# A change to a kernel

A Trainium2 kernel in Tile. Each change is traced through the code before it is run; then its result is given, and at the end why.

## The inputs

From the reference program:

~~~python
D_MODEL = 2048
BATCH = 1
SEQ = 256
DEPTH = 2
D_MIX = D_MODEL
GROUP_W = D_MIX // 4
LRU_W = GROUP_W
LRU_BLOCKS = 8
LRU_BLOCK_W = LRU_W // LRU_BLOCKS
LRU_CONV = 4
LRU_C = 8.0
ATT_HEADS = 8
ATT_KV_HEADS = 2
ATT_GROUP = ATT_HEADS // ATT_KV_HEADS
ATT_HEAD_DIM = GROUP_W // ATT_HEADS
ROPE_AXIS = ATT_HEAD_DIM // 2
ROPE_THETA = 10000.0
Q_BLOCK = 128
GRID_W = 64
HY_W = GROUP_W
HY_CONV = 3
HY_ORDER = 2
HY_BANDS = 8
HY_EMB = 2 * HY_BANDS + 1
HY_FFN = 64
HY_TARGET = 1e-2
HY_FAST_DECAY = 0.3
HY_SLOW_DECAY = 1.5
ML_HEADS = 4
ML_HEAD_DIM = GROUP_W // ML_HEADS
ML_CHUNK = 128
D_FF = -(-8 * D_MODEL // 768) * 256
EPS = 1e-6
IN_SIZES = (LRU_W, LRU_W, ATT_HEADS * ATT_HEAD_DIM, ATT_KV_HEADS * ATT_HEAD_DIM, ATT_KV_HEADS * ATT_HEAD_DIM, 3 * HY_W, GROUP_W, GROUP_W, GROUP_W, GROUP_W, 4 * ML_HEADS)
D_IN = sum(IN_SIZES)
kernel_name = 'hybrid_parallel_group_encoder'
~~~

The reference program's inputs, by name, type and shape:

~~~text
x: float32 [1, 256, 2048]
c: float32 [1, 2048]
w_in: float32 [2, 2048, 5392]
b_in: float32 [2, 5392]
w_out: float32 [2, 2048, 2048]
norm_mix_g: float32 [2, 2048]
norm_ffn_g: float32 [2, 2048]
ada_w: float32 [2, 2048, 12288]
ada_b: float32 [2, 12288]
lru_conv_w: float32 [2, 4, 512]
lru_conv_b: float32 [2, 512]
lru_wa: float32 [2, 2, 8, 64, 64]
lru_ba: float32 [2, 2, 512]
lru_wx: float32 [2, 2, 8, 64, 64]
lru_bx: float32 [2, 2, 512]
lru_lambda: float32 [2, 2, 512]
att_q_norm_g: float32 [2, 64]
att_k_norm_g: float32 [2, 64]
hy_conv_w: float32 [2, 3, 1536]
hy_conv_b: float32 [2, 1536]
hy_w1: float32 [2, 17, 64]
hy_b1: float32 [2, 64]
hy_w2: float32 [2, 64, 64]
hy_b2: float32 [2, 64]
hy_w3: float32 [2, 64, 2048]
hy_sin_freq: float32 [2, 64]
hy_decay: float32 [2, 2048]
hy_skip: float32 [2, 2, 512]
ml_norm_g: float32 [2, 512]
ffn_w1: float32 [2, 2048, 5632]
ffn_w3: float32 [2, 2048, 5632]
ffn_w2: float32 [2, 5632, 2048]
final_g: float32 [2048]
~~~

## The kernel

This version passes the check below. Parts that the changes do not touch are left out, as marked.

~~~python
import math
from contextlib import ExitStack
import numpy as np
import concourse.bacc as bacc
import concourse.bass as bass
import concourse.tile as tile
from concourse import mybir
from concourse.bass_utils import run_bass_kernel_spmd
F32 = mybir.dt.float32
F32R = mybir.dt.float32r
AF = mybir.ActivationFunctionType
ALU = mybir.AluOpType
AX = mybir.AxisListType
PSUM = bass.MemoryType.PSUM
P = 128
DEPTH = 2
D = 2048
T = 256
KT = D // P
DFF = 5632
FB = DFF // P
EPS = 1e-6
PARTS = ((0, 15), (15, 30), (30, 44))
BIG = 1e30
_W = dict(b_in=43, nmix=16, nffn=16, ada_b=96, lcw=16, lcb=4, lba=8, lbx=8, lam=8, qg=1, kg=1,
          hcw=36, hcb=12, skip=8, mlg=4, hb1=1, hb2=1, hsf=1, fin=16)
COL = {}
# ... lines 28 to 31 left out
NPAR = _o
_A_X, _A_G, _B_Q, _B_K, _B_V, _C_U, _D_Q, _D_K, _D_V, _D_O, _GATES = (
    0, 512, 1024, 1536, 1664, 1792, 3328, 3840, 4352, 4864, 5376)
def _in_columns():
    c = np.arange(P)
    blocks = []
    for half in range(2):
        for part in range(3):
            for i in range(2):
                blocks.append(_C_U + part * 512 + (half * 2 + i) * P + c)
    for base in (_D_Q, _D_K, _D_V):
        blocks += [base + i * P + c for i in range(4)]
    for i in range(4):
        blocks.append(np.concatenate([_B_Q + 64 * i + np.arange(64), _B_Q + 64 * (i + 4) + np.arange(64)]))
    blocks += [_B_K + c, _B_V + c]
    blocks += [_A_X + i * P + c for i in range(4)]
# ... lines 48 to 50 left out
IN_BLOCKS = _in_columns()
GATE_ROWS = np.concatenate([np.arange(4), 32 + np.arange(4), 64 + np.arange(4), 96 + np.arange(4)])
GATE_COLS = np.concatenate([_GATES + np.arange(4), _GATES + 8 + np.arange(4),
                            _GATES + 4 + np.arange(4), _GATES + 12 + np.arange(4)])
def _out_rows():
    r = [1024 + np.arange(1024)]
    for i in range(4):
        r += [512 + 64 * i + np.arange(64), 512 + 64 * (i + 4) + np.arange(64)]
    return np.concatenate(r + [np.arange(512)])
OUT_ROWS = _out_rows()
def _constants():
    f = np.float32
    c = {}
    c["ident"] = np.eye(P, dtype=f)
    misc = np.zeros((P, 16), f)
    misc[:, 0] = 1.0
# ... lines 67 to 84 left out
    col = np.tile(np.arange(64, dtype=f), T // 64)
# ... lines 86 to 114 left out
    fwd[:, T] = alt
    dft = np.zeros((P, 5, 512))
    for tt in range(2):
        dft[:, tt] = fwd[tt * P:(tt + 1) * P]
        dft[:, 2, tt * T:(tt + 1) * T] = var[tt * P:(tt + 1) * P].reshape(P, T)
    g = np.zeros((512, T))
    g[:T] = 2.0 * np.cos(w).T / 512.0
# ... lines 122 to 124 left out
    for i in range(2):
        dft[:, 3 + i, :T] = g[i * P:(i + 1) * P]
        dft[:, 3 + i, T:] = g[T + i * P:T + (i + 1) * P]
    c["dft"] = dft.astype(f)
    bands = np.linspace(1e-4, 7, 8, dtype=f)
    ang = (f(2.0 * math.pi) * pos / f(T))[:, None] * bands
# ... lines 131 to 133 left out
def _layout(i):
    a = {k: np.asarray(v) for k, v in i.items()}
    o = {}
    o["xT"] = a["x"][0].T.reshape(KT, P, T).transpose(1, 0, 2)
    o["c"] = a["c"]
    win = a["w_in"]
    sel = win[:, :, IN_BLOCKS.reshape(-1)].reshape(DEPTH, KT, P, 21, 256)
    o["w_in"] = sel.transpose(0, 3, 2, 1, 4)
    gate = np.zeros((DEPTH, D, P), win.dtype)
    gate[:, :, GATE_ROWS] = win[:, :, GATE_COLS]
    o["w_gate"] = gate.reshape(DEPTH, KT, P, P).transpose(0, 2, 1, 3)
    o["w_out"] = a["w_out"][:, OUT_ROWS].reshape(DEPTH, KT, P, 8, 256).transpose(0, 3, 2, 1, 4)
    w13 = np.stack([a["ffn_w1"], a["ffn_w3"]], axis=2).reshape(DEPTH, KT, P, 2, FB, P)
    o["w13"] = w13.transpose(0, 4, 2, 1, 3, 5).reshape(DEPTH, FB, P, KT, 256)
    o["w2"] = a["ffn_w2"].reshape(DEPTH, FB, P, 8, 256).transpose(0, 3, 2, 1, 4)
    o["ada"] = a["ada_w"].transpose(0, 2, 1).reshape(DEPTH, 96, P, D)
    def cols(v):
        return v.reshape(-1, P).T
    par = np.zeros((P, DEPTH, NPAR), np.float32)
    for l in range(DEPTH):
        def put(name, v):
            par[:v.shape[0], l, COL[name]:COL[name] + v.shape[1]] = v
# ... lines 156 to 158 left out
        put("b_in", b.T)
        put("nmix", cols(a["norm_mix_g"][l]))
        put("nffn", cols(a["norm_ffn_g"][l]))
        put("ada_b", cols(a["ada_b"][l]))
        put("lcw", cols(a["lru_conv_w"][l]))
        put("lcb", cols(a["lru_conv_b"][l]))
        put("lba", cols(a["lru_ba"][l]))
        put("lbx", cols(a["lru_bx"][l]))
        put("lam", cols(a["lru_lambda"][l]))
        put("qg", np.tile(a["att_q_norm_g"][l], 2)[:, None])
        put("kg", np.tile(a["att_k_norm_g"][l], 2)[:, None])
        put("hcw", cols(a["hy_conv_w"][l]))
        put("hcb", cols(a["hy_conv_b"][l]))
        put("skip", cols(a["hy_skip"][l]))
        put("mlg", cols(a["ml_norm_g"][l]))
        put("hb1", a["hy_b1"][l][:, None])
        put("hb2", a["hy_b2"][l][:, None])
        put("hsf", a["hy_sin_freq"][l][:, None])
        put("fin", cols(a["final_g"]))
    o["par"] = par
    lg = np.zeros((DEPTH, P, 2, 2, 4, P), np.float32)
    for k, name in enumerate(("lru_wa", "lru_wx")):
        w = a[name]
        for b in range(8):
            h = 64 * (b % 2)
            lg[:, h:h + 64, k, :, b // 2, h:h + 64] = w[:, :, b].transpose(0, 2, 1, 3)
    o["lru_w"] = lg.reshape(DEPTH, P, 16 * P)
    o["hy_w1"] = a["hy_w1"]
    o["hy_w2"] = a["hy_w2"]
    o["hy_w3"] = a["hy_w3"]
    o["hy_decay"] = a["hy_decay"]
    for k, v in _constants().items():
        o["k_" + k] = v
    return {k: np.ascontiguousarray(v) for k, v in o.items()}
LEAD, OUT_LEAD = 3, 5
class Lazy:
    def __init__(self, n, make):
        self.n, self.make, self.made = n, make, []
    def __len__(self):
        return self.n
    def __getitem__(self, k):
        while len(self.made) <= k:
            self.made.append(self.make(len(self.made)))
        return self.made[k]
class Net:
    NRAW, NHL, NADA = 5, 3, 2
    BUFS = dict(h=16, y=16, p=8, s=11, e=5)
    TAGS = dict(h="h", hw="h", dec="h", w3="h", pl="h",
                dft="y", spec="y", sl="y", yc="y", yd="y", yb="y", ya="y", g="y", lr="y", li="y", ad="p",
                p="p",
                he="s", hz="s", vt="s", hn="s", mask="s", gs="s", bs="s", ve="s", ht="s", hd="s",
                rope="s", perm="s", avt="s", aq="s", lw="s", xc="s", lh="s", lb="s",
                hsq="e", hs="e", ta="e", tb="e", me="e", pe="e", pt="e", lt="e")
    def __init__(self, ctx, tc, d):
        self.tc, self.nc, self.d = tc, tc.nc, d
        self.n = 0
        self.last = None
        e = ctx.enter_context
        self.cp = e(tc.tile_pool(name="cp", bufs=1))
        self.wp = e(tc.tile_pool(name="wp", bufs=self.NHL))
        self.sp = e(tc.tile_pool(name="sp", bufs=1))
        self.tp = e(tc.tile_pool(name="tp", bufs=5))
        self.yp = e(tc.tile_pool(name="yp", bufs=12))
        self.pa = e(tc.tile_pool(name="pa", bufs=3, space=PSUM))
        self.pm = e(tc.tile_pool(name="pm", bufs=5, space=PSUM))
        nc = self.nc
        self.par = self.cp.tile([P, DEPTH, NPAR], F32, name="par")
        nc.sync.dma_start(self.par, d["par"])
        self.ident = self.cp.tile([P, P], F32, name="ident")
        nc.sync.dma_start(self.ident, d["k_ident"])
        self.misc = self.cp.tile([P, 16], F32, name="misc")
        nc.sync.dma_start(self.misc, d["k_misc"])
        self.one = self.misc[:, 0:1]
    def nm(self, s):
        self.n += 1
        return f"{s}_{self.n}"
    def slot(self, s, dt=F32):
        tag = self.TAGS[s]
        return self.sp.tile([P, 512], dt, tag=tag, name=self.nm(s), bufs=self.BUFS[tag])
    def tmp(self, s, tag="tmp"):
        return self.tp.tile([P, T], F32, tag=tag, name=self.nm(s))
    def mtmp(self, s):
        return self.tmp(s, "mtmp")
    def tiny(self, n, s="v", tag="tiny"):
        t = self.yp.tile([P, 20], F32, tag=tag, name=self.nm(s))
        return t[:, :n]
    def bank(self, s="m"):
        return self.pm.tile([P, 512], F32, tag="m", name=self.nm(s))
    def pc(self, l, name, i=0, n=1):
        c = COL[name] + i
        return self.par[:, l, c:c + n]
    def load(self, dst, src):
        if self.last is None:
            self.nc.sync.dma_start(dst, src)
        else:
            with self.tc.issue_after(self.last):
                self.nc.sync.dma_start(dst, src)
    def weights(self, items):
        self.items = items
        self.n_dma = self.n_split = self.n_use = 0
        self.raw, self.hl = {}, {}
    def _load(self):
        ap, n = self.items[self.n_dma]
        t = self.wp.tile([P, 1024], F32, tag="raw", name=self.nm("raw"), bufs=self.NRAW)
        self.last = self.nc.sync.dma_start(t[:, :n], ap).ins
        self.raw[self.n_dma] = t
        self.n_dma += 1
    def _split(self):
        k = self.n_split
        n = self.items[k][1]
        t = self.raw.pop(k)
        with self.tc.high_priority(offset=1500):
            hi = self.wp.tile([P, 1024], F32R, tag="hi", name=self.nm("hi"))
            lo = self.wp.tile([P, 1024], F32R, tag="lo", name=self.nm("lo"))
            self.nc.scalar.activation(hi[:, :n], t[:, :n], AF.Copy)
            self.nc.vector.tensor_tensor(lo[:, :n], t[:, :n], hi[:, :n].bitcast(F32), ALU.subtract)
        self.hl[k] = (hi, lo)
        self.n_split += 1
    def next_weights(self):
        k = self.n_use
        while self.n_dma < min(len(self.items), k + self.NRAW):
            self._load()
        while self.n_split < min(len(self.items), k + self.NHL):
            self._split()
        self.n_use += 1
        return self.hl.pop(k)
    def abank(self):
        return self.pa.tile([P, 512], F32, tag="a", name=self.nm("a"))
    def product(self, banks, acts, m):
        mm = self.nc.tensor.matmul
        nk = len(acts)
        per = 8 // m
        for done in range(0, nk, per):
            use = [acts[done + i] for i in range(min(per, nk - done))]
            for ps in banks:
                hi, lo = self.next_weights()
                for i, a in enumerate(use):
                    for b in range(m):
                        o = ps[:, b * T:(b + 1) * T]
                        c = slice((i * m + b) * P, (i * m + b + 1) * P)
                        first = done + i == 0
                        last = done + i == nk - 1
                        mm(o, hi[:, c], a[:, :T], start=first and b == 0, stop=False, skip_group_check=True)
                        mm(o, hi[:, c], a[:, T:], start=False, stop=False, skip_group_check=True)
                        mm(o, lo[:, c], a[:, :T], start=False, stop=last, skip_group_check=True)
    def products(self, n, lead, acts):
        banks = [self.abank() if i < 3 else self.bank("a") for i in range(lead)]
        self.product(banks, acts, 2)
        yield from banks
        for _ in range(n - lead):
            ps = self.abank()
            self.product([ps], acts, 2)
            yield ps
    def split(self, dst, src):
        self.nc.scalar.activation(dst[:, :T], src, AF.Copy)
        self.nc.vector.tensor_tensor(dst[:, T:], src, dst[:, :T].bitcast(F32), ALU.subtract)
    def ada_init(self, order):
        nc = self.nc
        self.cb = self.cp.tile([P, D], F32, name="cb")
        nc.sync.dma_start(self.cb, self.d["c"].to_broadcast([P, D]))
        nc.scalar.activation(self.cb, self.cb, AF.Silu)
        self.mod = [self.cp.tile([P, 96], F32, name=f"mod{l}") for l in range(DEPTH)]
        self.acc = [self.cp.tile([P, 96, 2], F32, name=f"acc{l}") for l in range(DEPTH)]
        self.ada_items = [(l, b, h) for l, b in order for h in range(2)]
        self.ada_at = 0
        self.part = self.cp.tile([P, 32, 2], F32, name="part")
        self.ada_left = 0.0
    def ada(self, n, wide=False):
        nc = self.nc
        self.ada_left += n
        while self.ada_left >= 0.999 and self.ada_at < len(self.ada_items):
            self.ada_left -= 1
            l, b, h = self.ada_items[self.ada_at]
            self.ada_at += 1
            if wide and self.ada_at % 3:
                for q in range(2):
                    c = slice(h * 1024 + q * 512, h * 1024 + q * 512 + 512)
                    t = self.slot("ad")
                    self.load(t, self.d["ada"][l, b, :, c])
                    nc.vector.scalar_tensor_tensor(t, t, 1.0, self.cb[:, c], ALU.mult, ALU.mult,
                                                   accum_out=self.part[:, b, q:q + 1])
                nc.vector.tensor_tensor(self.acc[l][:, b, h:h + 1], self.part[:, b, 0:1], self.part[:, b, 1:2], ALU.add)
                if h == 1:
                    self.ada_sum(l, b)
                continue
            t = self.wp.tile([P, 1024], F32, tag="ada", name=self.nm("ada"), bufs=self.NADA)
            self.load(t, self.d["ada"][l, b, :, h * 1024:(h + 1) * 1024])
            nc.vector.scalar_tensor_tensor(t, t, 1.0, self.cb[:, h * 1024:(h + 1) * 1024], ALU.mult, ALU.mult,
                                           accum_out=self.acc[l][:, b, h:h + 1])
            if h == 1:
                self.ada_sum(l, b)
    def ada_sum(self, l, b):
        self.nc.vector.scalar_tensor_tensor(self.mod[l][:, b:b + 1], self.acc[l][:, b, 0:1], self.acc[l][:, b, 1:2],
                                            self.pc(l, "ada_b", b), ALU.add, ALU.add)
    def modc(self, l, j, k=0, n=1):
        return self.mod[l][:, j * 16 + k:j * 16 + k + n]
    def rsqrt(self, v, n):
        nc = self.nc
        r, a = self.tiny(n, "r"), self.tiny(n, "a")
        nc.scalar.activation(a, v, AF.Sqrt)
        nc.vector.reciprocal(r, a)
        b, c = self.tiny(n, "b"), self.tiny(n, "c")
        nc.vector.tensor_tensor(b, r, r, ALU.mult)
        nc.vector.scalar_tensor_tensor(b, b, -0.5, v, ALU.mult, ALU.mult)
        nc.vector.scalar_tensor_tensor(c, b, 1.5, r, ALU.add, ALU.mult)
        return c
    def square(self, k):
        nc = self.nc
        if k == 0:
            self.sq = self.cp.tile([P, T], F32, tag="sq", name=self.nm("sq"))
            nc.scalar.activation(self.sq, self.x[0], AF.Square)
            self.sqs = [self.sq]
            return
        t = self.tmp("sq")
        nc.scalar.activation(t, self.x[k], AF.Square)
        if k < KT - 2:
            nc.gpsimd.tensor_tensor(self.sq, self.sq, t, ALU.add)
        else:
            self.sqs.append(t)
    def rstd(self):
        nc = self.nc
        ps = self.bank("ss")
        for n, sq in enumerate(self.sqs):
            for tt in range(2):
                nc.tensor.matmul(ps[:, tt:tt + 1], sq[:, tt * P:(tt + 1) * P], self.one, start=n + tt == 0, stop=n == 2,
                                 skip_group_check=True)
        v, r = self.tiny(2), self.tiny(2)
        nc.vector.tensor_scalar(v, ps[:, :2], 1.0 / D, EPS, ALU.mult, ALU.add)
        nc.gpsimd.tensor_tensor(r, v, self.misc[:, 6:8], ALU.pow)
        pb = self.bank("rb")
        for tt in range(2):
            nc.tensor.transpose(pb[:, tt * P:(tt + 1) * P], r[:, tt:tt + 1].to_broadcast([P, P]), self.ident)
        return pb[:, :T]
    def norm(self, l, gname, jsh, jsc):
        nc = self.nc
        rb = self.rstd()
        def make(k):
            if self.first:
                self.ada(4, wide=True)
                self.first = k < KT - 1
            g = self.tiny(1, "g", "tinyn")
            nc.vector.scalar_tensor_tensor(g, self.modc(l, jsc, k), 1.0, self.pc(l, gname, k), ALU.add, ALU.mult)
            t = self.tmp("h")
            nc.vector.scalar_tensor_tensor(t, self.x[k], g, rb, ALU.mult, ALU.mult)
            h = self.slot("h", F32R)
            sh = self.modc(l, jsh, k)
            nc.scalar.activation(h[:, :T], t, AF.Identity, bias=sh)
            nc.vector.scalar_tensor_tensor(h[:, T:], t, sh, h[:, :T].bitcast(F32), ALU.add, ALU.subtract)
            return h
        return Lazy(KT, make)
    def dft(self):
        k = []
        for i in range(5):
            t = self.slot("dft")
            self.load(t, self.d["k_dft"][:, i])
            k.append(t)
        return k
    def sine(self, ps, b, sf):
        nc = self.nc
        z, n = self.mtmp("z"), self.mtmp("n")
        hi = float(np.float32(2 * math.pi))
        lo = float(2 * math.pi - np.float64(np.float32(2 * math.pi)))
        magic = 1.5 * 2.0 ** 23
        q = slice(0, 64)
        nc.vector.tensor_scalar(z[q], ps, b[q], sf[q], ALU.add, ALU.mult)
        nc.vector.tensor_scalar(n[q], z[q], 1.0 / (2 * math.pi), magic, ALU.mult, ALU.add)
        nc.vector.tensor_scalar(n[q], n[q], magic, None, ALU.subtract)
        nc.vector.scalar_tensor_tensor(z[q], n[q], -hi, z[q], ALU.mult, ALU.add)
        nc.vector.scalar_tensor_tensor(z[q], n[q], -lo, z[q], ALU.mult, ALU.add)
        nc.vector.tensor_scalar(z[q], z[q], 3.1415925, -3.1415925, ALU.min, ALU.max)
        h = self.mtmp("sin")
        nc.scalar.activation(h[q], z[q], AF.Sin)
        return h
    def spectra(self):
        nc, d = self.nc, self.d
        ft = self.mtmp("feat")
        nc.sync.dma_start(ft[:17, :], d["k_feat"])
        w, dc, w3 = [], [], {}
        for l in range(DEPTH):
            w.append(self.slot("hw"))
            nc.sync.dma_start(w[l][:17, 0:64], d["hy_w1"][l])
            nc.sync.dma_start(w[l][:64, 64:128], d["hy_w2"][l])
        for l in range(DEPTH):
            dc.append(self.slot("dec"))
            nc.sync.dma_start(dc[l][:4, :], d["hy_decay"][l].rearrange("(q c) -> q c", q=4))
            nc.scalar.activation(dc[l][:4, :], dc[l][:4, :], AF.Abs)
            for q in range(4):
                w3[l, q] = self.slot("w3")
                nc.sync.dma_start(w3[l, q][:64, :], d["hy_w3"][l, :, q * 512:(q + 1) * 512])
        dft = self.dft()
        h = [ft[:17, :]] * DEPTH
        for c, n, b in ((0, 17, "hb1"), (64, 64, "hb2")):
            for l in range(DEPTH):
                ps = self.bank()
                nc.tensor.matmul(ps[:64, :T], w[l][:n, c:c + 64], h[l], start=True, stop=True)
                h[l] = self.sine(ps[:64, :T], self.pc(l, b), self.pc(l, "hsf"))[:64, :]
        self.kept = nc.dram_tensor("spectra", (DEPTH, 2, 2, 3, P, 512), F32, kind="Internal").ap()
        self.rs = [[None, None] for _ in range(DEPTH)]
        for l in range(DEPTH):
            both = [self.spectrum(l, o, dft, h[l], w3, dc[l]) for o in range(2)]
            while both:
                both = [g for g in both if next(g, self) is not self]
    def spectrum(self, l, o, dft, h2, w3, dc):
        nc = self.nc
        hs = {}
        sq = self.slot("hsq")
        for dr in range(2):
            q = o * 2 + dr
            dec = self.bank()
            nc.tensor.matmul(dec, self.ident[:4, q:q + 1].to_broadcast([4, P]), dc[:4, :], start=True, stop=True)
            yield
            for tt in range(2):
                ps = self.bank()
                nc.tensor.matmul(ps, h2[:, tt * P:(tt + 1) * P], w3[l, q][:64, :], start=True, stop=True)
                e = self.slot("he")
                nc.scalar.activation(e, dec, AF.Exp, scale=self.misc[:, 4 + tt:5 + tt])
                nc.vector.tensor_tensor(e, ps, e, ALU.mult)
                hs[dr, tt] = e
                if dr == 0 and tt == 0:
                    nc.scalar.activation(sq, e, AF.Square)
                else:
                    s = self.slot("hs")
                    nc.scalar.activation(s, e, AF.Square)
                    nc.gpsimd.tensor_tensor(sq, sq, s, ALU.add)
                yield
        pl, mi = {}, {}
        for tt in range(2):
            f, b = hs[0, tt], hs[1, tt]
            m, mn = self.misc[:, 3 - 3 * tt:4 - 3 * tt], self.misc[:, 8 + tt:9 + tt]
            pl[tt], mi[tt] = self.slot("pl"), b
            nc.vector.scalar_tensor_tensor(pl[tt], b, m, f, ALU.mult, ALU.add)
            nc.vector.scalar_tensor_tensor(b, b, mn, f, ALU.mult, ALU.add)
            yield
        def tf(cols, src, tiles):
            ps = self.bank()
            for tt in range(2):
                nc.tensor.matmul(ps, cols(tt), src[tt], start=tt == 0, stop=tt == 1)
            for k, c in tiles:
                for hf in range(2):
                    if (k, hf) not in sl:
                        sl[k, hf] = self.slot("sl")
                    nc.scalar.activation(sl[k, hf][:, c * T:(c + 1) * T], ps[:, hf * T:(hf + 1) * T], AF.Copy)
        sl = {}
        tf(lambda tt: dft[tt][:, 0:P], pl, [(0, 0)])
        yield
        tf(lambda tt: dft[2][:, tt * T:tt * T + P], mi, [(0, 1), (1, 0)])
        yield
        tf(lambda tt: dft[2][:, tt * T + P:tt * T + T], pl, [(1, 1)])
        yield
        tf(lambda tt: dft[tt][:, P:2 * P], pl, [(2, 0)])
        yield
        tf(lambda tt: dft[tt][:, 3 * P:4 * P], mi, [(2, 1)])
        for (k, hf), t in sl.items():
            nc.scalar.dma_start(self.kept[l, hf, o, k], t)
        ps = self.bank()
        for ci in range(4):
            nc.tensor.matmul(ps[:, ci:ci + 1], sq[:, ci * P:(ci + 1) * P], self.one, start=True, stop=True)
        v = self.tiny(4)
        nc.vector.tensor_scalar(v, ps[:, :4], EPS, None, ALU.add)
        self.rs[l][o] = self.rsqrt(v, 4)
        yield
    def spectra_of(self, l, hf):
        s = []
        for o in range(2):
            s.append([self.slot("spec") for _ in range(3)])
            for k in range(3):
                self.load(s[o][k], self.kept[l, hf, o, k])
        return s
    def taps(self, src, dst, w, b, left):
        nc = self.nc
        nc.scalar.activation(dst, src, AF.Identity, bias=b, scale=w[left])
        for j, wj in enumerate(w):
            s = left - j
            if s > 0:
                nc.vector.scalar_tensor_tensor(dst[:, s:], src[:, :T - s], wj, dst[:, s:], ALU.mult, ALU.add)
            elif s < 0:
                nc.vector.scalar_tensor_tensor(dst[:, :s], src[:, -s:], wj, dst[:, :s], ALU.mult, ALU.add)
    def hyena(self, l, hf, pv, dft, spec, rs):
        nc = self.nc
        z = []
        for part in range(3):
            dst = self.slot("hz")
            for ci in range(2):
                ch = part * 4 + hf * 2 + ci
                self.taps(pv[part][:, ci * T:(ci + 1) * T], dst[:, ci * T:(ci + 1) * T],
                          [self.pc(l, "hcw", j * 12 + ch) for j in range(3)], self.pc(l, "hcb", ch), 1)
            z.append(dst)
        cur = z[0]
        for o in range(2):
            pt = self.bank()
            for tt in range(2):
                for ci in range(2):
                    nc.tensor.transpose(pt[:, tt * T + ci * P:tt * T + (ci + 1) * P],
                                        cur[:, ci * T + tt * P:ci * T + (tt + 1) * P], self.ident)
            vt = self.slot("vt")
            nc.scalar.activation(vt, pt, AF.Copy)
            ys = []
            for i in range(2):
                pu = self.bank()
                for c, base in ((0, 0), (1, 2)):
                    for tt in range(2):
                        nc.tensor.matmul(pu[:, c * T:(c + 1) * T], dft[tt][:, (base + i) * P:(base + i + 1) * P],
                                         vt[:, tt * T:(tt + 1) * T], start=tt == 0, stop=tt == 1)
                ta, tb = self.slot("ta"), self.slot("tb")
# ... lines 563 to 570 left out
                nc.gpsimd.tensor_tensor(tb[:, :T], tb[:, :T], tb[:, T:], ALU.add)
                ys.append((ta, tb))
            py = self.bank()
            nxt = self.slot("hn")
            for ci in range(2):
                o_ = py[:, ci * T:(ci + 1) * T]
                for i in range(2):
                    for c in range(2):
                        nc.tensor.matmul(o_, ys[i][c][:, ci * P:(ci + 1) * P],
                                         dft[3 + i][:, c * T:(c + 1) * T], start=(i, c) == (0, 0), stop=(i, c) == (1, 1))
                n_ = nxt[:, ci * T:(ci + 1) * T]
                nc.scalar.activation(n_, cur[:, ci * T:(ci + 1) * T], AF.Copy, scale=self.pc(l, "skip", o * 4 + hf * 2 + ci))
# ... lines 583 to 587 left out
        for ci in range(2):
            y = self.slot("yc", F32R)
            self.split(y, cur[:, ci * T:(ci + 1) * T])
            out.append(y)
        return out
    def attention(self, l, pq, pkv):
# ... lines 594 to 600 left out
        for tt in range(2):
            nc.tensor.transpose(pt[:, tt * P:(tt + 1) * P], pkv[:, T + tt * P:T + (tt + 1) * P], self.ident)
        vt = self.slot("avt")
        nc.scalar.activation(vt[:, :T], pt[:, :T], AF.Copy)
        ps = self.bank()
        for i in range(5):
            sq = self.mtmp("asq")
            nc.scalar.activation(sq, src[i], AF.Square)
            for tt in range(2):
                c = tt * 10 + i * 2
                nc.tensor.matmul(ps[:, c:c + 2], sq[:, tt * P:(tt + 1) * P], self.misc[:, 1:3], start=True, stop=True)
        v = self.tiny(20)
        nc.vector.tensor_scalar(v, ps[:, :20], 1.0 / 64, EPS, ALU.mult, ALU.add)
        r = self.rsqrt(v, 20)
        ps = self.bank()
        for tt in range(2):
            nc.tensor.transpose(ps[:10, tt * P:(tt + 1) * P], r[:, tt * 10:tt * 10 + 10], self.ident)
        rt = self.mtmp("rt")
        nc.scalar.activation(rt[:10, :], ps[:10, :T], AF.Copy)
        rot = []
        for i in (4, 0, 1, 2, 3):
            pb = self.bank()
            nc.tensor.matmul(pb[:, :T], perm[(i + 1) // 4][:10, (i + 1) % 4 * P:((i + 1) % 4 + 1) * P], rt[:10, :],
                             start=True, stop=True)
            q, a = self.slot("aq"), self.mtmp("aa")
            nc.vector.scalar_tensor_tensor(q[:, :T], src[i], self.pc(l, "kg" if i == 4 else "qg"), pb[:, :T],
                                           ALU.mult, ALU.mult)
            pr = self.bank()
            nc.tensor.matmul(pr[:, :T], perm[0][:, :P], q[:, :T], start=True, stop=True)
            nc.vector.tensor_tensor(a, pr[:, :T], rope[:, T:], ALU.mult)
            nc.gpsimd.tensor_tensor(q[:, T:], q[:, :T], rope[:, :T], ALU.mult)
            nc.vector.tensor_tensor(q[:, :T], q[:, T:], a, ALU.add)
            rot.append(q)
        k, qs = rot[0], rot[1:]
        out = []
        for i in range(4):
            half = [slice(hh * 64, hh * 64 + 64) for hh in range(2)]
            sc, pe, pT = [], [], []
            for hh in range(2):
                sc.append(self.bank())
                for qt in range(2):
                    nc.tensor.matmul(sc[hh][:, qt * T:(qt + 1) * T], qs[i][half[hh], qt * P:(qt + 1) * P],
                                     k[half[hh], :T], start=True, stop=True)
            for hh in range(2):
                mx, sm = self.tiny(2), self.tiny(2)
                nc.vector.tensor_reduce(mx, sc[hh].rearrange("p (a b) -> p a b", a=2), AX.X, ALU.max)
                nc.vector.tensor_scalar(mx, mx, -0.125, None, ALU.mult)
                pe.append(self.slot("pe"))
                for qt in range(2):
                    c = slice(qt * T, (qt + 1) * T)
# ... lines 651 to 656 left out
            for hh in range(2):
                pb = self.bank()
                for kt in range(2):
                    for qt in range(2):
                        nc.tensor.transpose(pb[:, kt * T + qt * P:kt * T + (qt + 1) * P],
                                            pe[hh][:, qt * T + kt * P:qt * T + (kt + 1) * P], self.ident)
                pT.append(self.slot("pt"))
                nc.scalar.activation(pT[hh], pb, AF.Copy)
            po = self.bank()
            for hh in range(2):
                for kt in range(2):
                    nc.tensor.matmul(po[half[hh], :T], vt[:, kt * P + hh * 64:kt * P + hh * 64 + 64],
                                     pT[hh][:, kt * T:(kt + 1) * T], start=kt == 0, stop=kt == 1)
            y = self.slot("yb", F32R)
            self.split(y, po[:, :T])
            out.append(y)
        return out
    def mlstm(self, l, pq, pk, pv, gates):
# ... lines 675 to 677 left out
        a, lf = self.mtmp("ga"), self.mtmp("lf")
        nc.scalar.activation(a, gates, AF.Abs)
        nc.scalar.activation(a, a, AF.Exp, scale=-1.0)
        nc.scalar.activation(a, a, AF.Ln, bias=1.0)
        nc.vector.scalar_tensor_tensor(lf, gates, 0.0, a, ALU.min, ALU.subtract)
        ps = self.bank()
# ... lines 684 to 699 left out
        ps = self.bank()
        for tt in range(2):
# ... lines 702 to 707 left out
        for tt in range(2):
# ... lines 709 to 720 left out
        for hp in range(2):
# ... lines 722 to 747 left out
            for tt in range(2):
# ... lines 749 to 769 left out
                for j in range(2):
# ... lines 771 to 776 left out
                    nc.scalar.activation(s[:, :P], o, AF.Square, accum_out=ss[:, k:k + 1])
        v = self.tiny(8)
        nc.vector.tensor_scalar(v, ss, 1.0 / P, EPS, ALU.mult, ALU.add)
        r = self.rsqrt(v, 8)
        out = []
        for hp in range(2):
            pb = self.bank()
            for tt in range(2):
                for j in range(2):
                    o = ht[tt, hp][:, j * P:(j + 1) * P]
                    k = tt * 4 + hp * 2 + j
                    nc.vector.tensor_scalar(o, o, r[:, k:k + 1], None, ALU.mult)
                    nc.tensor.transpose(pb[:, j * T + tt * P:j * T + (tt + 1) * P], o, self.ident)
            hn = self.slot("hd")
            for j in range(2):
                nc.scalar.activation(hn[:, j * T:(j + 1) * T], pb[:, j * T:(j + 1) * T], AF.Copy,
                                     scale=self.pc(l, "mlg", hp * 2 + j))
            out.append(hn)
        return out
    def softplus(self):
        nc = self.nc
        lam = self.cp.tile([P, DEPTH, 8], F32, name="lam")
        x, z, z2, s = (self.cp.tile([P, DEPTH, 8], F32, name=n) for n in ("sx", "sz", "sz2", "ss"))
        for l in range(DEPTH):
            nc.vector.tensor_copy(lam[:, l], self.pc(l, "lam", 0, 8))
        nc.scalar.activation(x, lam, AF.Abs)
        nc.scalar.activation(x, x, AF.Exp, scale=-1.0)
        nc.vector.tensor_scalar(z, x, 2.0, None, ALU.add)
        nc.vector.reciprocal(z, z)
        nc.vector.tensor_tensor(z, z, x, ALU.mult)
        nc.vector.tensor_tensor(z2, z, z, ALU.mult)
        nc.vector.tensor_scalar(s, z2, 2.0 / 17, 2.0 / 15, ALU.mult, ALU.add)
        for k in range(13, 0, -2):
            nc.vector.tensor_tensor(s, s, z2, ALU.mult)
            nc.vector.tensor_scalar(s, s, 2.0 / k, None, ALU.add)
        nc.vector.tensor_tensor(s, s, z, ALU.mult)
        nc.vector.tensor_scalar(lam, lam, -1.0, 0.0, ALU.mult, ALU.max)
        nc.vector.tensor_tensor(s, s, lam, ALU.add)
        self.sp4 = self.cp.tile([P, DEPTH, 8], F32, name="sp4")
        self.sp8 = self.cp.tile([P, DEPTH, 8], F32, name="sp8")
        nc.vector.tensor_scalar(self.sp4, s, 4.0, None, ALU.mult)
        nc.vector.tensor_scalar(self.sp8, s, -8.0, None, ALU.mult)
    def rglru(self, l, px):
# ... lines 820 to 824 left out
        for i in range(2):
            t = self.slot("xc")
            for j in range(2):
                k = i * 2 + j
                self.taps(px[i][:, j * T:(j + 1) * T], t[:, j * T:(j + 1) * T],
                          [self.pc(l, "lcw", q * 4 + k) for q in range(4)], self.pc(l, "lcb", k), 2)
            xc.append(t)
        it = [(dr, i, j) for dr in range(2) for i in range(2) for j in range(2)]
        r, gi, th = ({(dr, i): self.slot(n) for dr in range(2) for i in range(2)} for n in ("lr", "li", "lt"))
        def cut(j):
            return slice(j * T, (j + 1) * T)
        for dr in range(2):
            for i in range(2):
                for g, t, bn in ((0, r, "lba"), (1, gi, "lbx")):
                    ps = self.bank()
                    for j in range(2):
                        k = i * 2 + j
                        nc.tensor.matmul(ps[:, cut(j)], wg[g * 2 + dr][:, k * P:(k + 1) * P], xc[i][:, cut(j)],
                                         start=True, stop=True)
                        nc.scalar.activation(t[dr, i][:, cut(j)], ps[:, cut(j)], AF.Sigmoid,
                                             bias=self.pc(l, bn, dr * 4 + k))
# ... lines 846 to 869 left out
    def gated(self, h, g, s):
        out = []
        for i in range(2):
            self.nc.vector.tensor_tensor(h[i], h[i], g[i], ALU.mult)
            for j in range(2):
                y = self.slot(s, F32R)
                self.split(y, h[i][:, j * T:(j + 1) * T])
                out.append(y)
        return out
    def proj(self, l, h, blk, func=AF.Identity, scale=False):
        nc = self.nc
        ps = next(self.banks)
        o = self.slot("p")
        for b in range(2):
# ... lines 884 to 887 left out
            else:
                nc.scalar.activation(o[:, c], ps[:, c], func, bias=self.pc(l, "b_in", blk + b))
        self.ada(self.rate)
        return o
    def mixer(self, l, h):
        nc = self.nc
        yc = []
        self.banks = self.products(21, LEAD, h)
        dft = None
        for hf in range(2):
            pv = [self.proj(l, h, hf * 6 + i * 2) for i in range(3)]
            dft = dft or self.dft()
            spec = self.spectra_of(l, hf)
            yc += self.hyena(l, hf, pv, dft, spec, self.rs[l])
        dq = [self.proj(l, h, 12 + i * 2, scale=True) for i in range(2)]
        dk = [self.proj(l, h, 16 + i * 2) for i in range(2)]
        dv = [self.proj(l, h, 20 + i * 2) for i in range(2)]
        ps = self.abank()
# ... lines 906 to 919 left out
    def add_to_stream(self, l, acts, jg, squares, lead):
        for j, ps in enumerate(self.products(8, lead, acts)):
            for b in range(2):
                k = j * 2 + b
                self.nc.vector.scalar_tensor_tensor(self.x[k], ps[:, b * T:(b + 1) * T], self.modc(l, jg, k),
                                                    self.x[k], ALU.mult, ALU.add)
                if squares:
                    self.square(k)
            self.ada(self.rate)
    def ffn(self, l, h):
        nc = self.nc
        for p, (k0, k1) in enumerate(PARTS):
            gs = []
            for ps in self.products(k1 - k0, 1 if p else LEAD, h):
# ... lines 934 to 937 left out
                self.split(g, s)
                gs.append(g)
                self.ada(32 / 14 if p == 0 else self.rate)
            self.add_to_stream(l, gs, 5, p == len(PARTS) - 1, 1)
    def weight_items(self):
        d, it = self.d, []
        def put(aps, k0, k1, w=256):
            per = 1024 // w
            for k in range(k0, k1, per):
                n = min(per, k1 - k)
                it.extend((ap[:, k:k + n, :].rearrange("p a b -> p (a b)"), n * w) for ap in aps)
        def pairs(aps, lead, k0=0, k1=KT):
            put(aps[:lead], k0, k1)
            for ap in aps[lead:]:
                put([ap], k0, k1)
        for l in range(DEPTH):
            w = [d["w_in"][l, j] for j in range(21)]
            pairs(w[:12], LEAD)
            put([d["w_gate"][l]], 0, KT, P)
            pairs(w[12:], 1)
            pairs([d["w_out"][l, j] for j in range(8)], OUT_LEAD)
            for p, (k0, k1) in enumerate(PARTS):
                pairs([d["w13"][l, j] for j in range(k0, k1)], 1 if p else LEAD)
                pairs([d["w2"][l, j] for j in range(8)], 1, k0, k1)
        return it
    def run(self, out):
        nc, d = self.nc, self.d
        xs = self.cp.tile([P, KT, T], F32, name="x")
        self.x = [xs[:, k] for k in range(KT)]
        for q in range(4):
            nc.sync.dma_start(xs[:, q * 4:q * 4 + 4], d["xT"][:, q * 4:q * 4 + 4])
        for k in range(KT):
            self.square(k)
        order = [(0, j * 16 + k) for k in range(16) for j in (1, 0)]
        order += [(0, j * 16 + k) for j in (2, 4, 3, 5) for k in range(16)]
        order += [(1, j * 16 + k) for j in (1, 0, 2, 4, 3, 5) for k in range(16)]
        self.ada_init(order)
        self.first = True
        h = self.norm(0, "nmix", 0, 1)
        self.spectra()
        self.weights(self.weight_items())
        self.bqs = self.cp.tile([P, DEPTH, 4], F32, name="bqs")
        nc.vector.tensor_scalar(self.bqs, self.par[:, :, COL["b_in"] + 12:COL["b_in"] + 16], P ** -0.5, None, ALU.mult)
        self.softplus()
        rates = ((96 / 29, 64 / 50), (96 / 29, 0.0))
        for l in range(DEPTH):
            h = h or self.norm(l, "nmix", 0, 1)
            self.rate = rates[l][0]
            y = self.mixer(l, h)
            self.add_to_stream(l, y, 2, True, OUT_LEAD)
            h = self.norm(l, "nffn", 3, 4)
            self.rate = rates[l][1]
            self.ffn(l, h)
            h = None
        rb = self.rstd()
        for q in range(4):
            t = self.wp.tile([P, 4, T], F32, tag="raw", name=self.nm("o"), bufs=self.NRAW)
            for i in range(4):
                k = q * 4 + i
                nc.vector.scalar_tensor_tensor(t[:, i], self.x[k], self.pc(0, "fin", k), rb, ALU.mult, ALU.mult)
            nc.sync.dma_start(out[:, q * 4:q * 4 + 4], t)
def kernel(**inputs):
    arrays = _layout(inputs)
    nc = bacc.Bacc("TRN2", target_bir_lowering=False, num_devices=1)
    d = {k: nc.dram_tensor("in_" + k, v.shape, F32, kind="ExternalInput").ap() for k, v in arrays.items()}
    out = nc.dram_tensor("out_0", (P, KT, T), F32, kind="ExternalOutput").ap()
    with tile.TileContext(nc) as tc, ExitStack() as ctx:
        Net(ctx, tc, d).run(out)
    r = run_bass_kernel_spmd(nc, [{"in_" + k: v for k, v in arrays.items()}], core_ids=[0])
    return np.ascontiguousarray(r.results[0]["out_0"].transpose(2, 1, 0)).reshape(1, T, D)
~~~

## The check

Each version is built for the chip and then run in the instruction-level simulator with its race detector on. The run must end, and the outputs must be finite and agree with the reference within bounds. A version can fail by a data race, a semaphore race, a deadlock, NaN or inf, wrong values, a read of memory that it has not written, or a refusal by the build. The simulator fills memory that was never written with NaN and refuses most reads of bytes that still belong to an earlier tile. Tile gives a tile its slot at its first write; tiles of one tag take their slots in the order in which the code first writes them, while other ready work may be reordered; a deadlock over slots is found when the kernel is built. The race detector takes semaphore waits and drains, with what follows from them, as order. Queue order serves between TensorE's matmuls and transposes, except in the row-tile case below; on another engine it does not order a compute instruction's write after an earlier compute instruction's read, whatever the distance. It also counts as data races, when nothing orders them, two engines on one PSUM bank and 32-partition quadrant, reads included; two matmuls from different row tiles of one tiling mode into one bank and quadrant; and two Pool instructions in which different Q7 cores both read or both write the same 16 partitions, the cores being counted from each operand's start partition. A wait on an engine's compute instruction covers its earlier compute instructions. Most reads of SBUF or PSUM bytes last written under another tensor's name are refused, padding included.

## Change 1, to the kernel above

~~~diff
--- before.py
+++ after.py
@@ -191,6 +191,7 @@
         o["k_" + k] = v
     return {k: np.ascontiguousarray(v) for k, v in o.items()}
 LEAD, OUT_LEAD = 3, 5
+PRE = 8
 class Lazy:
     def __init__(self, n, make):
         self.n, self.make, self.made = n, make, []
@@ -203,7 +204,7 @@
 class Net:
     NRAW, NHL, NADA = 5, 3, 2
     BUFS = dict(h=16, y=16, p=8, s=11, e=5)
-    TAGS = dict(h="h", hw="h", dec="h", w3="h", pl="h",
+    TAGS = dict(h="h", w3="y", pl="s",
                 dft="y", spec="y", sl="y", yc="y", yd="y", yb="y", ya="y", g="y", lr="y", li="y", ad="p",
                 p="p",
                 he="s", hz="s", vt="s", hn="s", mask="s", gs="s", bs="s", ve="s", ht="s", hd="s",
@@ -239,8 +240,8 @@
         return self.tp.tile([P, T], F32, tag=tag, name=self.nm(s))
     def mtmp(self, s):
         return self.tmp(s, "mtmp")
-    def tiny(self, n, s="v", tag="tiny"):
-        t = self.yp.tile([P, 20], F32, tag=tag, name=self.nm(s))
+    def tiny(self, n, s="v"):
+        t = self.yp.tile([P, 20], F32, tag="tiny", name=self.nm(s))
         return t[:, :n]
     def bank(self, s="m"):
         return self.pm.tile([P, 512], F32, tag="m", name=self.nm(s))
@@ -274,12 +275,15 @@
             self.nc.vector.tensor_tensor(lo[:, :n], t[:, :n], hi[:, :n].bitcast(F32), ALU.subtract)
         self.hl[k] = (hi, lo)
         self.n_split += 1
-    def next_weights(self):
+    def fetch(self):
         k = self.n_use
         while self.n_dma < min(len(self.items), k + self.NRAW):
             self._load()
         while self.n_split < min(len(self.items), k + self.NHL):
             self._split()
+    def next_weights(self):
+        k = self.n_use
+        self.fetch()
         self.n_use += 1
         return self.hl.pop(k)
     def abank(self):
@@ -393,10 +397,9 @@
         nc = self.nc
         rb = self.rstd()
         def make(k):
-            if self.first:
-                self.ada(4, wide=True)
-                self.first = k < KT - 1
-            g = self.tiny(1, "g", "tinyn")
+            while self.ada_at < 4 * k + 4 and not l and jsh == 0:
+                self.ada(1, wide=True)
+            g = self.yp.tile([P, 1], F32, tag="g", name=self.nm("g"))
             nc.vector.scalar_tensor_tensor(g, self.modc(l, jsc, k), 1.0, self.pc(l, gname, k), ALU.add, ALU.mult)
             t = self.tmp("h")
             nc.vector.scalar_tensor_tensor(t, self.x[k], g, rb, ALU.mult, ALU.mult)
@@ -433,43 +436,54 @@
         nc, d = self.nc, self.d
         ft = self.mtmp("feat")
         nc.sync.dma_start(ft[:17, :], d["k_feat"])
-        w, dc, w3 = [], [], {}
+        w = self.cp.tile([64, DEPTH, P], F32, name="hw")
         for l in range(DEPTH):
-            w.append(self.slot("hw"))
-            nc.sync.dma_start(w[l][:17, 0:64], d["hy_w1"][l])
-            nc.sync.dma_start(w[l][:64, 64:128], d["hy_w2"][l])
-        for l in range(DEPTH):
-            dc.append(self.slot("dec"))
-            nc.sync.dma_start(dc[l][:4, :], d["hy_decay"][l].rearrange("(q c) -> q c", q=4))
-            nc.scalar.activation(dc[l][:4, :], dc[l][:4, :], AF.Abs)
-            for q in range(4):
-                w3[l, q] = self.slot("w3")
-                nc.sync.dma_start(w3[l, q][:64, :], d["hy_w3"][l, :, q * 512:(q + 1) * 512])
+            nc.sync.dma_start(w[:17, l, 0:64], d["hy_w1"][l])
+            nc.sync.dma_start(w[:64, l, 64:], d["hy_w2"][l])
+        w3 = self.third(0)
         dft = self.dft()
         h = [ft[:17, :]] * DEPTH
         for c, n, b in ((0, 17, "hb1"), (64, 64, "hb2")):
             for l in range(DEPTH):
                 ps = self.bank()
-                nc.tensor.matmul(ps[:64, :T], w[l][:n, c:c + 64], h[l], start=True, stop=True)
+                nc.tensor.matmul(ps[:64, :T], w[:n, l, c:c + 64], h[l], start=True, stop=True)
                 h[l] = self.sine(ps[:64, :T], self.pc(l, b), self.pc(l, "hsf"))[:64, :]
         self.kept = nc.dram_tensor("spectra", (DEPTH, 2, 2, 3, P, 512), F32, kind="Internal").ap()
         self.rs = [[None, None] for _ in range(DEPTH)]
         for l in range(DEPTH):
-            both = [self.spectrum(l, o, dft, h[l], w3, dc[l]) for o in range(2)]
-            while both:
+            both = [self.spectrum(l, o, dft, h[l], w3) for o in range(2)]
+            for n in range(14):
                 both = [g for g in both if next(g, self) is not self]
-    def spectrum(self, l, o, dft, h2, w3, dc):
+                self.early(2.2)
+                if n == 6 and l + 1 < DEPTH:
+                    w3 = self.third(l + 1)
+    def third(self, l):
+        w3 = [self.slot("w3") for _ in range(4)]
+        for q in range(4):
+            self.nc.sync.dma_start(w3[q][:64, :], self.d["hy_w3"][l, :, q * 512:(q + 1) * 512])
+        dc = w3[0][64:68, :]
+        self.nc.sync.dma_start(dc, self.d["hy_decay"][l].rearrange("(q c) -> q c", q=4))
+        self.nc.scalar.activation(dc, dc, AF.Abs)
+        return w3
+    def early(self, n):
+        self.ada(min(n, 64 - self.ada_at), wide=True)
+        k = min(self.ada_at // 4, KT)
+        if k:
+            self.h0[k - 1]
+        if k >= PRE and not self.n_dma:
+            self.fetch()
+    def spectrum(self, l, o, dft, h2, w3):
         nc = self.nc
         hs = {}
         sq = self.slot("hsq")
         for dr in range(2):
             q = o * 2 + dr
             dec = self.bank()
-            nc.tensor.matmul(dec, self.ident[:4, q:q + 1].to_broadcast([4, P]), dc[:4, :], start=True, stop=True)
+            nc.tensor.matmul(dec, self.ident[64:68, 64 + q:65 + q].to_broadcast([4, P]), w3[0][64:68, :], start=True, stop=True)
             yield
             for tt in range(2):
                 ps = self.bank()
-                nc.tensor.matmul(ps, h2[:, tt * P:(tt + 1) * P], w3[l, q][:64, :], start=True, stop=True)
+                nc.tensor.matmul(ps, h2[:, tt * P:(tt + 1) * P], w3[q][:64, :], start=True, stop=True)
                 e = self.slot("he")
                 nc.scalar.activation(e, dec, AF.Exp, scale=self.misc[:, 4 + tt:5 + tt])
                 nc.vector.tensor_tensor(e, ps, e, ALU.mult)
@@ -972,10 +986,10 @@
         order += [(0, j * 16 + k) for j in (2, 4, 3, 5) for k in range(16)]
         order += [(1, j * 16 + k) for j in (1, 0, 2, 4, 3, 5) for k in range(16)]
         self.ada_init(order)
-        self.first = True
-        h = self.norm(0, "nmix", 0, 1)
+        self.weights(self.weight_items())
+        self.h0 = h = self.norm(0, "nmix", 0, 1)
+        self.early(8)
         self.spectra()
-        self.weights(self.weight_items())
         self.bqs = self.cp.tile([P, DEPTH, 4], F32, name="bqs")
         nc.vector.tensor_scalar(self.bqs, self.par[:, :, COL["b_in"] + 12:COL["b_in"] + 16], P ** -0.5, None, ALU.mult)
         self.softplus()
~~~

### Trace

1. Hunks in order.
- `PRE = 8`: threshold for the first weight fetch.
- `TAGS`: `hw` and `dec` are removed; `w3` moves from h to y (16 slots); `pl` moves from h to s (11 slots).
- `tiny` loses its `tag` argument.
- `fetch` is split out of `next_weights` (raw 5 slots, hi/lo 3 each).
- `make`: ada catch-up loop; `g` gets tag "g", `[P, 1]`.
- `spectra`: `w` becomes a cp tile `[64, 2, 128]`; `third` loads w3 per layer and puts the decay on partitions 64:68 of `w3[0]`; 14 rounds, each with `early(2.2)`.
- `spectrum`: the `dec` matmul takes operands from partition 64.
- `run`: `weights`, then `norm`, `early(8)`, `spectra`; `self.first` is gone.

2. Is the `dec` value preserved? `ident[64:68, 64+q]` is one-hot at local row q, broadcast to `[4, P]`. `w3[0][64:68]` holds |decay| in 4 rows. Both operands start at partition 64, a legal row position by the Trainium skill, "TensorE: Matmul & The Clock Gate". The DMA and the `Abs` in `third` write those bytes under w3's name before the read. The selection is the same as before.

3. Can two row tiles write one bank? The Trainium skill, "PSUM — Partial Sum Buffer", warns that different row tiles must not write one bank together. `dec` has K=4 at row 64 and is the only matmul in its tile. The `w3[q][:64]` matmul writes a separate `ps = self.bank()`. When an "m" slot is reused, the new tile waits for the old one's release. That release follows the ACT or DVE readers (`Exp` on `dec`, `tensor_tensor` on `ps`), which waited for the earlier matmul. A semaphore chain therefore separates the two writers.

4. Rounds. `spectrum` yields 6 times in the dr loop, 2 for pl, 4 in tf and 1 at the end, 13 in all. Rounds 0 to 12 reach every yield, and round 13 exhausts both generators. The last w3 reads fall in round 5. `third(1)` at n=6 rebinds `w3`, but the layer 0 generators keep their own list.

5. Ada count. `early(8)` gives `ada_at` 8 and k=2, so h0[0] and h0[1] are made. Items 4k..4k+3 are (j=1,k) and (j=0,k) with both halves, which `make(k)` needs. The 28 rounds add 2.2 each: about 38 after layer 0, reaching 64 near round 25. Example at 62 with leftover 0.8: min(2.2, 2) gives 2.8 and two items. The leftover stays below 0.999, so the count does not pass 64. The total before the mixer is 64, the same number as the 16×4 earlier, and the rates are unchanged. `part` is indexed with b<32, inside its 32 rows.

6. Tag y. Layer 0 holds w3 (4) and dft (5), plus w3 of layer 1 (4) from n=6. The sl tiles number 6 per spectrum, 12 per layer.
- The layer 0 w3 readers are all coded before `third(1)`, so those 4 slots come free.
- The steady holders are dft 5 and w3 4, which leaves 7 slots for sl.
- Round 8: (0,·) for both o, 4 tiles.
- Round 9: o=0 adds (1,0) and (1,1), total 6. o=1 adds (1,0), total 7. Then o=1 asks for (1,1), the eighth.
- In that `tf`, `tiles` is `[(0, 1), (1, 0)]`, so k=1 allocates both hf values.

7. When does any slot come free for that eighth tile?
- sl tiles are released only after `nc.scalar.dma_start(self.kept[...], t)`, coded after the fifth tf in round 12.
- The store of `sl[0,hf]` of o=0 depends by data only on its two column writes, from rounds 8 and 9. Both have slots and are coded before the blocked write.
- Tile may move ready work of other kinds ahead. These DMAs are not first writes of a tag, so the two stores can be scheduled while o=1's (1,1) waits. That frees 2 slots.
- The count is consistent with the passing code. There dft 5 plus sl 12 is 17 against 16 slots, so one early store was already needed.
- After round 9, four sl[0,·] tiles are complete and storable. After round 10 the sl[1,·] tiles are too. The k=2 tiles need 4 slots and find them.
- No y wait points back at itself.

8. Tag s, 11 slots, now with `pl`. Per layer there are 8 `he` tiles live through round 5.
- Round 6: `pl[0]` for o=0 is the 9th and for o=1 the 10th.
- Round 7: `pl[1]` for o=0 is the 11th and for o=1 the 12th.
- `f = hs[0, tt]` is last read by the two `scalar_tensor_tensor` lines of its round. So hs[0,0] of both o is released in round 6.
- Peak demand is 10 after round 6 dropping to 8, then 10 again. That is under 11.
- Layer 1's `he` tiles wait only on layer 0 readers, such as the `scalar_tensor_tensor` lines and the tf matmuls.

9. Tag "m", 5 banks. `rb` from `rstd` stays live until `make(15)`, near layer 1 round 11. In the dr loop there are `rb`, two `dec` tiles and `ps` tiles, so 2 banks rotate. Each `ps` frees after its multiply. In tf, a `ps` waits on sl slots, which step 7 frees without any bank. `make` needs no bank, only ada data through tags p and ada, which only ada uses at this stage. No cycle forms.

10. Tags h, tiny, g, mtmp.
- h now holds only the 16 norm tiles in 16 slots.
- `rsqrt` results in `rs` occupy 4 of 12 tiny slots, as before.
- `g` has its own tag and is read once.
- mtmp use in `sine` is untouched.

11. Early `fetch` at `ada_at` ≥ 32 (layer 0, round 10 or 11). It loads 5 raw tiles and splits 3, filling exactly NRAW and NHL with no wait. In the mixer, k=0 finds `n_dma` 5 and `n_split` 3 and pops item 0. `self.last` is now set, so later `load` calls queue behind an SP DMA that has a free slot. The splits depend only on DMAs.

12. Space and reads. `hw` adds 2×128×4 = 1024 bytes per partition. Tag g (4 bytes, padded) replaces tinyn (80 bytes, padded) at 12 slots, no growth. The total cannot be formed from the printed lines, and the growth is small. The matmul reads `w[:17, l, 0:64]` and `w[:64, l, 64:128]`, both DMA-written; `w[:64, l, 64:]` is 64 wide. Any use of `tiny` with a tag in the left-out lines is unseen.

13. Weighing. No fault is certain on the printed lines. The possible ones rank as follows: a slot deadlock in y, closed by the early `kept` stores; a row-tile bank conflict from `dec`, closed by release after the `Exp` read; SBUF overflow from 1 KiB. The riskiest new access is o=1's `sl[1,1]` write with y full, freed by `dma_start(self.kept[l, hf, o, k], t)` for k=0. The forecast is a pass.

Verdict before the run: it passes the check (chance of passing: 66 in 100).

### Result

The version passed the check.

## Why change 1 passed

A near version deadlocked:

~~~text
DeadlockException: Deadlock detected!
Tile hi_384_1492 (needed by I-1494, InstActivation from kernel.py::274) is waiting for a slot of tag 'hi' of pool 'wp' (bufs=3); all of that tag's slots are held by hi_375_1402, hi_378_1432, hi_381_1462.
Tile pl_292_959 (needed by I-960, InstTensorScalarPtr from kernel.py::500) is waiting for a slot of tag 'h' of pool 'sp' (bufs=16); all of that tag's slots are held by h_109_405, h_132_473, h_146_518, h_169_587, h_178_619, h_218_738, h_234_784, h_253_841, h_271_894, h_285_936, h_37_210, h_40_217, h_91_352, pl_286_939, pl_287_942, pl_291_956.
[cut]
~~~

From that version to this one (the hunks that bear on the fault; 6 others are left out):

~~~diff
--- before.py
+++ after.py
@@ -205,5 +205,5 @@
     NRAW, NHL, NADA = 5, 3, 2
     BUFS = dict(h=16, y=16, p=8, s=11, e=5)
-    TAGS = dict(h="h", hw="h", dec="h", w3="h", pl="h",
+    TAGS = dict(h="h", w3="y", pl="s",
                 dft="y", spec="y", sl="y", yc="y", yd="y", yb="y", ya="y", g="y", lr="y", li="y", ad="p",
                 p="p",
~~~

The weak place is tag `h`, 16 slots. `early` now calls `self.h0[k - 1]` during `spectra`, and those tiles are read only by the mixer's products, so they keep their slots. The original kernel was protected because `Lazy` made them in the mixer, after `spectra`. `TAGS = dict(h="h", w3="y", pl="s",` leaves tag `h` to the 16 norm tiles alone.

The near version kept `pl="h"`. After 20 rounds, 8 + 20×2.2 = 52 ada items give 13 norm tiles. The message lists 13 `h` tiles and 3 `pl` tiles, 16 in all, with `pl_292_959` waiting as layer 1's fourth `pl`. The cut message does not show the cycle. Likely, the o=1 `sl` tiles need that `pl`; the later `sl` tiles of o=0 queue behind them, the "m" banks fill, and o=0's `pl` tiles are never released. The `hi_384_1492` wait likely follows from the stalled mixer.

The rule comes from the code and the message: tiles of one tag that must be live together have to fit `BUFS`. In tag `s`, `he` and `pl` peak at 10 of 11, because `hs[0, tt]` is freed in the round that writes `pl[tt]`. A chip run is not run.

The trace in hindsight. The forecast was right. Steps 8 and 10 decided it: `h` holds only 16 norm tiles, and `s` peaks at 10 of 11. Step 5's "Example at 62 with leftover 0.8" is a state the loop never reaches: the count goes 60 (leftover 0.8), 63, 64. Its total of 64 stands. Step 13 ranked tag `y` riskiest; the near version's message names tag `h`. Step 7 rested on Tile scheduling the `kept` stores early and on the passing code's 17 against 16. Step 12 left the space total and unseen `tiny` calls open. The pass settles all three for the build and the simulator.

To carry over. When a change makes long-lived tiles earlier, recount every tag they share at the point of greatest overlap, adding the tiles held for a later phase to those the current phase needs together, against the tag's `bufs`.
